# A change to a kernel

A Trainium2 kernel in raw Bass. Each change is traced through the code before it is run; then its result is given, and at the end why.

## The inputs

From the reference program:

~~~python
D_MODEL = 1024
BATCH = 1
SEQ = 256
DEPTH = 1
GRID_W = 64
N_META = 16
EPS = 1e-6
NA_HEADS = 8
NA_HEAD_DIM = 64
NA_WIDTH = NA_HEADS * NA_HEAD_DIM
NA_WIN_H = 8
NA_WIN_W = 16
HG_HEADS = 4
HG_DK = 128
HG_DV = 128
HG_KDIM = HG_HEADS * HG_DK
HG_VDIM = HG_HEADS * HG_DV
HG_CHUNK = 16
D_FF = 4 * D_MODEL
IN_SPLIT = (NA_WIDTH, NA_WIDTH, NA_WIDTH,
            HG_KDIM, HG_KDIM, HG_KDIM, HG_VDIM, HG_VDIM,
            D_MODEL, D_MODEL)
IN_COLS = sum(IN_SPLIT)
DEPTH_2 = 2
CHUNK = 64
POOL_WINDOWS = (2, 4, 8, 16)
POOL_GROUP = D_MODEL // 4
POOL_WIDTH = 4 * POOL_GROUP
SGU_LEN = 128
SGU_HEAD_DIM = 128
SGU_WIDTH = D_MODEL
SGU_HEADS = SGU_WIDTH // SGU_HEAD_DIM
GLA_HEADS = 4
GLA_KW = D_MODEL // 2
GLA_VW = D_MODEL
GLA_DK = GLA_KW // GLA_HEADS
GLA_DV = GLA_VW // GLA_HEADS
GLA_RANK = 16
GLA_TAU = 16.0
SB_HEAD_DIM = 128
SB_WIDTH = D_MODEL
SB_HEADS = SB_WIDTH // SB_HEAD_DIM
SB_QBLOCK = 128
EVEN_IN = sum(EVEN_SIZES)
ODD_IN = sum(ODD_SIZES)
N_ODD = DEPTH_2 // 2
def setup_inputs(seed=0):
    out = dict(first_inputs(seed))
    for name, value in second_inputs(seed + 1).items():
        if name != "x":
            out[name + "_2"] = value
    return out
def setup_inputs(seed=0):
    import zlib
    import numpy as np
    out = dict(_drawn_inputs(seed))
    spreads = {}
    factors = {'hg_norm': 3.026,
     'na_rpb': 6.484,
     'hg_lb_logits': 3.232,
     'pool_scale_2': 4.539,
     'sgu_norm_g_2': 8.0,
     'sgu_b_2': 3.517,
     'gla_gate_b_2': 7.006,
     'gla_norm_g_2': 8.0}
    for name, (base, spread) in spreads.items():
        noise = np.random.default_rng([zlib.crc32(name.encode()), seed]).standard_normal(out[name].shape)
        drawn = base * np.exp(spread * noise) if base else spread * noise
        out[name] = __import__('jax').numpy.asarray(drawn.astype(out[name].dtype))
    for name, factor in factors.items():
        out[name] = (out[name] * factor).astype(out[name].dtype)
    return out
~~~

## The kernel

This version passes the check below. Parts that the changes do not touch are left out, as marked.

~~~python
from contextlib import ExitStack
import numpy as np
import concourse.bass as bass
from concourse import mybir
F32 = mybir.dt.float32
F32R = mybir.dt.float32r
U8 = mybir.dt.uint8
ALU = mybir.AluOpType
ACT = mybir.ActivationFunctionType
AX = mybir.AxisListType
EPS = 1e-6
NRAW = 6
# ... lines 13 to 23 left out
CCOLS = {}
for _n, _w in [("ident", 128), ("ones", 128), ("negones", 128), ("neguc", 128), ("strict", 128), ("negsb", 128),
               ("m64", 64), ("cinv", 64), ("tril", 128)]:
    CCOLS[_n] = (sum(w for _, w in CCOLS.values()), _w)
NCST = sum(w for _, w in CCOLS.values())
# ... lines 29 to 32 left out
def plan():
    out = []
    def mat(name, c0, c1, k0=0, nk=8, w=256, two=False):
        n = 1024 // w
        for i, q in in_order((c1 - c0) // w, nk // n, two):
            out.append(("m", name, k0 + n * q, n, c0 + w * i, w))
# ... lines 39 to 80 left out
    for n, u in enumerate(out):
# ... lines 82 to 91 left out
SHARED = {"gla_act": ("la", "decay", "glr", "go_ln", "go_rs", "go_sq"),
# ... lines 93 to 97 left out
          "breaking_dve": ("sb_l", "sb_masked", "sb_plus", "sb_sum"),
# ... lines 99 to 114 left out
    def up(self, name, *events):
        key = SHARE.get(name, name)
        assert self.by.setdefault(key, self.owner) == self.owner, name
        self.n[key] = self.last[name] = self.n.get(key, 0) + 1
        for ev in events:
            assert not self.known or self.value[name, ev] == self.n[key], (name, ev)
            self.value[name, ev] = self.n[key]
        return self.of(name), 1
    def at(self, name, event):
        return self.of(name), self.value[name, event] if self.known else self.value.get((name, event), 1)
# ... lines 125 to 128 left out
class Idle:
    def does(self, *a, **k):
        return self
    wait_ge = then_inc = dma_start = matmul = transpose = activation = copy = mul = preload_act_table_set = does
    copy_predicated = memset = reciprocal = scalar_tensor_tensor = tensor_copy = does
    tensor_reduce = tensor_scalar = tensor_tensor = tensor_tensor_scan = does
class Engine:
    def __init__(self, real):
        self.real, self.reached = real, {}
    def wait_ge(self, sem, value):
        if self.reached.get(sem.name, 0) < value:
            self.reached[sem.name] = value
            self.real.wait_ge(sem, value)
    def dma_start(self, *a, **k):
        return self.real.dma_start(*a, **k)
    def matmul(self, *a, **k):
        return self.real.matmul(*a, **k)
# ... lines 146 to 149 left out
    def copy(self, *a, **k):
        return self.real.copy(*a, **k)
# ... lines 152 to 157 left out
    def memset(self, *a, **k):
        return self.real.memset(*a, **k)
# ... lines 160 to 169 left out
    def tensor_tensor(self, *a, **k):
        return self.real.tensor_tensor(*a, **k)
    def tensor_tensor_scan(self, *a, **k):
        return self.real.tensor_tensor_scan(*a, **k)
class Walk:
# ... lines 175 to 190 left out
    def tiles(self, label, name, c0, c1, start, unit, leave, k0=0, nk=8, width=256, t0=0):
        nb, kn = width // 128, 8 if width == 128 else 4
        for n, q in in_order((c1 - c0) // width, nk // kn, label in BY_TURNS):
# ... lines 194 to 196 left out
            j = self.unit_of[name, k0 + kn * q, c0 + width * n]
# ... lines 198 to 204 left out
    def rows(self, label, name, c0, c1, start, unit, leave):
        width = min(512, c1 - c0)
        kn = 1024 // width
        for col in range(c0, c1, width):
            start(col - c0)
            for q in range(0, 8, kn):
                j = self.unit_of[name, q, col]
                self.feed(j)
                unit(j, q, kn, width, col - c0)
# ... lines 214 to 216 left out
            leave(col - c0)
            self.left.add((label, col - c0))
# ... lines 219 to 229 left out
def in_turn(*runs):
    runs = list(runs)
    while runs:
        for r in list(runs):
            try:
                next(r)
            except StopIteration:
                runs.remove(r)
                continue
# ... lines 239 to 241 left out
def build(nc, ws, par, cst, msk, xt, xk, biasd, negwd, late, bsd, wtd, crd, out):
    items = plan()
    mats = [i for i, it in enumerate(items) if it[0] == "m"]
    last_ada = max(i for i, it in enumerate(items) if it[0] == "a")
    unit_of = {(items[i][1], items[i][2], items[i][4]): j for j, i in enumerate(mats)}
    with ExitStack() as ctx:
        def sbt(stack, name, shape, dt=F32):
            return stack.enter_context(nc.sbuf_tensor(name, shape, dt))
        def sem(name):
            return ctx.enter_context(nc.semaphore(name))
        c = Counts(sem)
        up, at, now = c.up, c.at, c.now
# ... lines 254 to 261 left out
        B0s = [sbt(ctx, f"B0{n}", [128, 2112], F32R) for n in "hl"]
# ... lines 263 to 265 left out
        C = sbt(ctx, "C", [128, NCST])
# ... lines 267 to 282 left out
        XU = [sbt(pxu, f"XU{n}", [128, 8, 320], F32R) for n in "hl"]
# ... lines 284 to 316 left out
        Xl = [sbt(phg, f"Xl{i}", [128, 2, 256]) for i in range(2)]
# ... lines 318 to 323 left out
        oS = [Xl[i // 2][:, i % 2, :] for i in range(4)]
# ... lines 325 to 328 left out
        B1s = [sbt(ph2, f"B1{n}", [128, 2112], F32R) for n in "hl"]
# ... lines 330 to 380 left out
        dl = sbt(pgl, "dl", [128, 4, 4])
        oG = [flat(z[:, 2 * i:2 * i + 2, :]) for z in (A2, A3) for i in range(2)]
        pgl.close()
        psb = ExitStack()
# ... lines 385 to 390 stand in the diff
        banks = [ctx.enter_context(nc.psum_tensor(f"bank{i}", [128, 512], F32)) for i in range(8)]
        bank_of = {}
        def bk(*key):
            return banks[bank_of[key]] if c.known or key in bank_of else banks[0]
# ... lines 395 to 406 left out
        def cst_(name, n=None):
            a, w = CCOLS[name]
            return C[:, a:a + (n or w)]
# ... lines 410 to 414 left out
        raw_sem = [sem(f"raw{i}") for i in range(NRAW)]
        x_sem = [sem(f"l_x{i}") for i in range(4)]
        one = {n: sem("l_" + n) for n in ("cst", "par", "crow", "bias", "negw", "h", "msk", "wT", "bS", "late", "w0", "out")}
        def landed(i):
            return raw_sem[i % NRAW], 16 * (i // NRAW + 1)
# ... lines 420 to 422 left out
        def slot(i):
            return raw[:, i % NRAW, :]
        def streams(j):
            _, name, _, _, col, _ = items[mats[j]]
            return any(name == n and c0 <= col < c1 for n, c0, c1 in (
# ... lines 428 to 461 left out
        def u_parts(g):
            return (B0, XA)[g % 2]
        def sync_program(e):
            c.start("sp")
# ... lines 466 to 471 stand in the diff
                if i == 4:
                    e.dma_start(C[:, :], cst).then_inc(one["cst"], 16)
                if i == mats[even0 + AHEAD] + NRAW:
                    e.wait_ge(*at("x2_low", 7))
                    e.wait_ge(*at("x2_high", 7))
                    e.dma_start(wT[:, :, :], wtd).then_inc(one["wT"], 16)
                    e.dma_start(bS[:, :, :], bsd).then_inc(one["bS"], 16)
                if i >= NRAW:
                    if items[i - NRAW][0] == "m":
                        e.wait_ge(*low_at(mats.index(i - NRAW)))
                    else:
                        e.wait_ge(*at("ada", i - NRAW))
                        if i - NRAW == last_ada:
                            e.dma_start(crow[:, :], late).then_inc(one["late"], 16)
                e.dma_start(slot(i), ws[i]).then_inc(raw_sem[i % NRAW], 16)
            for g in range(4):
                e.wait_ge(*at("out", g))
                e.dma_start(out[:, 2 * g:2 * g + 2, :], wide(gc, g)).then_inc(one["out"], 16)
            e.wait_ge(one["out"], 64)
        def tensor_program(e):
# ... lines 492 to 497 left out
            class Banks:
                def __init__(self, base):
                    self.base, self.freed, self.i = base, [()] * 4, 0
                def take(self, *key):
# ... lines 502 to 509 left out
                    return banks[self.base + n]
# ... lines 511 to 513 left out
            def three(dst, a, b, first, last, low_first):
                for n, (i, j) in enumerate([(1, 0), (0, 0), (0, 1)] if low_first else [(0, 1), (0, 0), (1, 0)]):
                    m = e.matmul(dst, a[i], b[j], start=first and n == 0, stop=last and n == 2)
                return m
            def three_wide(dst, a, b, first, last):
                width = dst.shape[1]
                for n, (i, j) in enumerate([(0, 1), (0, 0), (1, 0)]):
# ... lines 521 to 531 left out
            def t_tiles(label, name, c0, c1, X, ready, freed, k0=0, nk=8, n0=0, n1=256, width=256, xk=0, t0=0,
                        ring_of=lambda t: main):
                if label not in ALONE:
                    t_pairs(label, name, c0, c1, X, ready, freed, main, k0, t0, None, nk, n0, xk)
# ... lines 536 to 539 left out
                def unit(j, q, kn, tiles):
# ... lines 541 to 544 left out
                    hi, lo = (x.rearrange("p (k n) -> p k n", n=width) for x in half(j))
                    todo = [(k, b, t) for k in range(kn) for b, t in enumerate(tiles)]
                    if label == "oo2":
                        todo.sort(key=lambda z: z[1])
                    for k, b, t in todo:
# ... lines 550 to 555 left out
                        m = three(bk(label, t)[:, 0:n1 - n0], (hi[:, k, s], lo[:, k, s]),
# ... lines 557 to 564 left out
                w.tiles(label, name, c0, c1, start, unit, leave, k0, nk, width, t0)
# ... lines 566 to 568 left out
            def t_pairs(label, name, c0, c1, X, ready, freed, ring, k0=0, t0=0, group=None, nk=8, n0=0, xk=0):
# ... lines 570 to 575 left out
                def unit(j, q, kn, tiles):
                    e.wait_ge(*low_at(j))
                    hi, lo = (x.rearrange("p (k n) -> p k n", n=256) for x in half(j))
                    for k in range(4):
                        for event in ready(xk + q + k):
                            e.wait_ge(*at(*event))
                        for b, t in enumerate(tiles):
                            s = slice(128 * b, 128 * b + 128)
                            m = three(of(tile(label, t)), (hi[:, k, s], lo[:, k, s]),
# ... lines 585 to 590 left out
                w.tiles(label, name, c0, c1, start, unit, leave, k0, nk, t0=t0)
            def t_rows(label, name, c0, c1, X, ready, freed, tokens):
# ... lines 593 to 595 left out
                def unit(j, q, kn, width, col):
                    e.wait_ge(*low_at(j))
                    hi, lo = (x.rearrange("p (k n) -> p k n", n=width) for x in half(j))
                    for b, (t0, t1) in enumerate(tokens):
                        for k in range(kn):
# ... lines 601 to 603 left out
                            if t0 == META2:
                                e.wait_ge(*at("meta2", 0))
                                m = two_wide(bk(label, col, b)[0:t1 - t0, 0:width], XAh[:, q + k, t0:t1],
                                             (lo[:, k, :], hi[:, k, :]), q + k == 0, last)
                            else:
                                m = three_wide(bk(label, col, b)[0:t1 - t0, 0:width],
                                               (X[0][:, q + k, t0:t1], X[1][:, q + k, t0:t1]),
                                               (hi[:, k, :], lo[:, k, :]), q + k == 0, last)
# ... lines 612 to 617 left out
                w.rows(label, name, c0, c1, start, unit, leave)
            def square_sum(site, k, *freed):
# ... lines 620 to 622 left out
                e.wait_ge(one["cst"], 16)
                e.matmul(bk("sums", site)[:, 0:256], cst_("ones"),
# ... lines 625 to 628 left out
            def square_sums(site, last, *freed, todo=((5,), (6, 7))):
                todo = list(todo)
                def go():
# ... lines 632 to 634 left out
                sums.append(go)
# ... lines 636 to 641 left out
                return lambda k: (("xa_high", (site, k)), ("xa_low", (site, k)))
            X, XM = XA, (XAh, XAl)
            units = []
            def mean_squares():
# ... lines 646 to 651 stand in the diff
                    e.matmul(ps[:, 0:272], cst_("ones"), sq[0][:, :], start=True, stop=True).then_inc(
                        *up("sums", ("mix", 7)))
                    side.give(("sums", "mix"), ("rs", "mix"))
            sums.append(mean_squares)
# ... lines 656 to 659 left out
            def attention():
                for s in range(10):
# ... lines 662 to 672 left out
                    if 1 <= s <= 8:
                        S, ps = sP[(s - 1) % 3], side.take("turn", s - 1)
                        e.wait_ge(*at("prob", s - 1))
                        e.wait_ge(one["cst"], 16)
                        e.transpose(ps[:, 0:128], S[:, 0:128], cst_("ident"))
                        e.transpose(ps[0:112, 256:384], S[:, 64:176], cst_("ident"))
                        e.transpose(ps[0:112, 384:512], S[:, 208:320], cst_("ident"))
                        e.transpose(ps[:, 128:256], S[:, 288:416], cst_("ident")).then_inc(*up("turn", s - 1))
# ... lines 681 to 703 left out
            for b, t in enumerate((0, 144, 64)):
                m = e.matmul(ps[:, 2 * b:2 * b + 2], rsK[:, t:t + 128], cst_("ident", 2), start=True, stop=True)
# ... lines 706 to 714 left out
            def recurrence():
                yield
                def levels(g):
                    for b in LEVELS:
# ... lines 719 to 729 left out
                                m = e.matmul(ps[0:32, 256 * hh:256 * hh + 256], Hm[:, 2 * g + hh, :],
                                             ff[:, 2 * g + hh, :], start=True, stop=True)
                            side.give(("level", g, b), ("at_meta", g))
# ... lines 733 to 743 stand in the diff
                for hh in range(4):
                    ps = side.take("ro", hh)
                    e.wait_ge(*at("at_diag", (hh // 2, 64)))
# ... lines 747 to 758 left out
                    e.matmul(bk("rsum", hh // 2)[:, 256 * (hh % 2):256 * (hh % 2) + 256], cst_("ones"),
# ... lines 760 to 782 left out
            def up_tiles(g, c0, c1, t0=0):
                t_pairs(f"up{g}", "w_up", 1024 * g + c0, 1024 * g + c1, B1, unnormed("mlp"),
# ... lines 785 to 805 left out
            def pool_product(n):
                j = unit_of["pool_w", 4 * n, 0]
                e.wait_ge(*low_at(j))
                hi, lo = (x.rearrange("p (k n) -> p k n", n=256) for x in half(j))
                for t in range(4 * n, 4 * n + 4):
# ... lines 811 to 813 left out
                    for k in range(2):
# ... lines 815 to 817 left out
                        m = three(tile("pw", t), (hi[:, kk, s], lo[:, kk, s]),
# ... lines 819 to 850 left out
            def odd_first():
                for step in range(1, 12):
                    if step == 6:
                        for g in range(2):
                            ps = side.take("lr", g)
                            e.wait_ge(*at("glr", 0))
                            e.wait_ge(one["late"], 16)
# ... lines 858 to 864 left out
            def go_sum(hh):
# ... lines 866 to 868 left out
                e.matmul(bk("gsum", hh // 2)[:, 256 * (hh % 2):256 * (hh % 2) + 256], cst_("ones"),
                         sq_of("go", (hh, 0))[:, 0:256], start=True, stop=True).then_inc(*up("go_sum", hh))
            def gla():
                for _ in range(5):
                    yield
                for hh in range(4):
# ... lines 875 to 891 left out
                    ps = side.take("go", hh)
# ... lines 893 to 900 left out
                    m.then_inc(*up("go", hh))
                    side.give(("go", hh), ("go_copy", hh))
# ... lines 903 to 935 left out
            def breaking(hh):
# ... lines 937 to 940 left out
                e.wait_ge(*at("sb_k", hh))
                e.matmul(ps[:, 0:256], kk[:, j, 0:128], qq[:, j, :], start=True, stop=True)
                e.matmul(ps[:, 256:384], kk[:, j, 128:256], qq[:, j, 128:256], start=True,
                         stop=True).then_inc(*up("sz", hh))
# ... lines 945 to 954 stand in the diff
                e.wait_ge(*at("sb_w", hh))
                e.wait_ge(*at("sb_v", (p, 1)))
                e.matmul(ps[:, 0:256], vv[:, 0, 128 * j:128 * j + 128], zs[hh % 3][:, 0:256], start=True, stop=False)
                e.matmul(ps[:, 128:256], vv[:, 1, 128 * j:128 * j + 128], zs[hh % 3][:, 256:384], start=False,
# ... lines 959 to 973 left out
            for label, c0, c1 in (("oo1", 0, 768), ("oo2", 768, 1024)):
                t_tiles(label, "odd_out", c0, c1, (B1h, B1l), lambda k: [("yb1_high", k), ("yb1_low", k)],
                        lambda t: [("h_oo", (1, t))], k0=8, t0=c0 // 128)
            for k in (6, 7):
                square_sum("out", k, ("rs", "out"))
        def scalar_program(e):
# ... lines 980 to 986 left out
            def feed_for(j):
                for i, u, it in feed.until(j + 1 + LEAD):
                    if it[0] == "m":
# ... lines 990 to 992 left out
                        if u == 0:
                            e.copy(half(u)[0][:, 512:1024], slot(i)[:, 512:1024]).then_inc(*up("high", u))
                        else:
                            e.copy(half(u)[0], slot(i)).then_inc(*up("high", u))
# ... lines 997 to 1012 left out
            def tiles(label, name, c0, c1, leave, **k):
                w.tiles(label, name, c0, c1, nothing, nothing, leave, **k)
# ... lines 1015 to 1026 left out
            def to(label, dst, name, event, scale=None, n=256):
                def leave(ts):
                    for t in ts:
                        e.wait_ge(*at("mm", (label, t)))
                        if scale is None:
                            e.copy(dst(t), tile(label, t, n)).then_inc(*up(name, event(t)))
# ... lines 1033 to 1048 left out
            def rsqrt(site, ps, N, after, rs=rsB):
                e.wait_ge(*at(*after))
# ... lines 1051 to 1057 left out
            def shift_high(dst, layer):
                e.copy(dst[:, :, 256:258], bc(adaT[:, layer, 0:8], [[1, 8], [0, 2]])).then_inc(
                    *up("shift_high", layer))
            def shifted_high(site, layer, k):
                e.wait_ge(*at("xn", (site, k)))
                e.wait_ge(*at("mm", xa_end[site]))
                e.activation(XAh[:, k, 16:272], va[k % 3], ACT.Identity, bias=adaT[:, layer, k:k + 1]).then_inc(
                    *up("xa_high", (site, k)))
# ... lines 1066 to 1073 stand in the diff
                e.wait_ge(x_sem[k // 2], 16)
                e.activation(XUh[:, k, 0:272], hK[:, k, :], ACT.Identity, scale=par_("norm_mix", k)).then_inc(
                    *up("xu_high", ("mix", k)))
                if k == 0:
                    e.wait_ge(one["w0"], 16)
                    e.copy(half(0)[0][:, 0:512], slot(0)[:, 0:512]).then_inc(*up("first_high", 0))
# ... lines 1080 to 1090 left out
            e.dma_start(h[:, :, :], xt).then_inc(one["h"], 16)
            e.dma_start(bias[:, :, :], biasd).then_inc(one["bias"], 16)
            e.dma_start(negw[:, :], negwd).then_inc(one["negw"], 16)
            def scaled():
                for _ in range(8):
                    yield
                for k in range(8):
                    e.wait_ge(*at("xn", ("mix", k)))
                    e.copy(XAh[:, k, 0:272], vt_of("mix", k)[:, :]).then_inc(*up("xa_high", ("mix", k)))
# ... lines 1100 to 1109 left out
            def attention():
                for s in range(10):
# ... lines 1112 to 1119 left out
                    if 1 <= s <= 8:
# ... lines 1121 to 1125 left out
                        e.copy(PT[hh % 2][:, :], ps[:, 0:256])
                        e.copy(PTm[hh % 2][:, :], ps[0:112, 256:512]).then_inc(*up("turned", hh))
                        yield
                    if s >= 2:
                        if s % 2:
                            p = s // 2 - 1
                            e.wait_ge(*at("pv", s - 2))
                            e.copy(by_eights(B0h[:, p, :]), eights(bk("pv", p)[:, 0:256])).then_inc(*up("na_high", p))
# ... lines 1134 to 1140 left out
            def meta_rows(label, N, M):
                def leave(col):
                    for b in range(3):
                        d, n = (M[:, :], 32) if b == 0 else (N[:, b - 1, :], 128)
                        e.wait_ge(*at("mm", (label, col, b)))
                        e.copy(d, bk(label, col, b)[0:n, :]).then_inc(*up(label, (col, b)))
                return leave
            def rows(label, name, c0, c1, leave):
                w.rows(label, name, c0, c1, nothing, nothing, leave)
            w.side[:] = [in_turn(scaling, attention())]
            w.steps = 2
            e.dma_start(crow[:, :], crd).then_inc(one["crow"], 16)
            e.wait_ge(*at("rcol_turn", 0))
            e.copy(rcol[:, :], bk("rcol")[:, 0:6]).then_inc(*up("rcol", 0))
# ... lines 1155 to 1166 left out
            e.dma_start(m32, msk).then_inc(one["msk"], 16)
            e.wait_ge(one["crow"], 16)
            e.activation(flat(gna[:, 0:4, :]), crow[:, :], ACT.Tanh, scale=0.5).then_inc(*up("par", "c"))
            def recurrence():
                yield
                def levels(g):
                    e.wait_ge(*at("gates", ("zb", 2 * g + 1)))
                    e.copy(SF[g][:, :, :], wide(ff, g))
                    e.copy(EP[g][:, :, :], wide(fb, g)).then_inc(*up("factors", g))
                    F_, B_, KF, KB = (wide(z, g) for z in (ff, fb, kf, kb))
                    last = None
                    for b in LEVELS:
                        if 0 < b < 256:
                            fh, bh, kfh, kbh, xh, yh = (halves(z, b) for z in (
                                F_, B_, KF, KB, Xl[g][:, :, :], Yl[g][:, :, :]))
# ... lines 1182 to 1188 left out
                            e.copy(yh[1], fh[1]).then_inc(*up("xy", (g, b, 0)))
                            e.copy(yh[0], bh[0]).then_inc(*up("xy", (g, b, 1)))
                            e.copy(xh[0], kfh[0]).then_inc(*up("xy", (g, b, 2)))
                            e.copy(xh[1], kbh[1]).then_inc(*up("xy", (g, b, 3)))
                        last = b
                        yield
                        if b == 128:
                            e.wait_ge(*at("level", (g, b)))
                            e.copy(scores(b, g), bk("level", g, b)[:, :].rearrange(
                                "p (h t c) -> p h t c", h=2, t=2)).then_inc(*up("at_off", g))
                        elif b == 256:
                            e.wait_ge(*at("level", (g, b)))
                            e.copy(ATm[:, 2 * g:2 * g + 2, :],
# ... lines 1202 to 1221 left out
                for hh in range(4):
                    e.wait_ge(*at("ro_gated", hh))
                    e.copy(B0h[:, 4 + hh, 0:256], oS[hh]).then_inc(*up("hg_high", hh))
# ... lines 1225 to 1228 left out
            def g20(ts):
                for t in ts:
                    if t < 4:
                        thr.give(tanh_of("g20", t, tile("g20", t), ("g", t)), ("silu", ("g", t)))
                        continue
# ... lines 1234 to 1241 left out
            def mixed(ts):
                for t in ts:
                    e.wait_ge(*at("mixed", t))
                    e.wait_ge(*at("mm", xa_end["x2"]))
                    e.copy(XAh[:, t, 16:272], gna[:, t, :]).then_inc(*up("x2_high", t))
# ... lines 1247 to 1255 left out
            def up_to(label, g):
                def leave(ts):
# ... lines 1258 to 1263 left out
                    for t in ts:
# ... lines 1265 to 1270 left out
                        e.copy(u_parts(g)[0][:, t, 0:256], u2[m][:, :]).then_inc(*up("u_high", (g, t)))
# ... lines 1272 to 1322 left out
            def pool_side():
                for g in range(4):
                    for _ in range(3 + g // 2):
                        yield
                    for n in range(2):
                        e.wait_ge(*at("pf", g))
                        e.wait_ge(*at("mm", b_end["p"]))
                        e.copy(B1h[:, 2 * g + n, 0:256], pf[g % 2][:, n, :]).then_inc(*up("p_high", 2 * g + n))
            w.side.append(pool_side())
            def straight(label, dst):
                def leave(col):
                    for b in range(2):
                        e.wait_ge(*at("mm", (label, col, b)))
                        e.copy(dst(col, b), bk(label, col, b)[:, :]).then_inc(*up(label, (col, b)))
# ... lines 1337 to 1360 left out
            def pool_product(n):
                feed_for(unit_of["pool_w", 4 * n, 0])
                for t in range(4 * n, 4 * n + 4):
                    e.wait_ge(*at("ya0", t))
                    e.wait_ge(*at("mm", b_end["ya0"]))
                    e.copy(B0h[:, t, 0:256], vt_of("ya0", t)[:, 0:256]).then_inc(*up("ya0_high", t))
# ... lines 1367 to 1371 left out
            def yb0_high(t):
                e.wait_ge(*at("yb0", t))
                e.wait_ge(*at("mm", b_end["yb0"]))
                e.copy(B1h[:, t, 0:256], vt_of("yb0", t)[:, 0:256]).then_inc(*up("yb0_high", t))
# ... lines 1376 to 1427 left out
            def gla():
# ... lines 1429 to 1448 left out
                for hh in range(4):
# ... lines 1450 to 1452 left out
                    for v in range(2):
# ... lines 1454 to 1456 left out
                        sq_at["go", (hh, v)] = ns[v]
# ... lines 1458 to 1471 left out
                for j in range(8):
# ... lines 1473 to 1476 left out
                    e.copy(B0h[:, j, 0:256], oG[j // 2][:, 256 * (j % 2):256 * (j % 2) + 256]).then_inc(
# ... lines 1478 to 1483 left out
            rows("gv", "odd_in", 1024, 2048, straight("gv", lambda col, b: gv[:, b, col:col + 512]))
            table(EXP_SET)
            w.steps = 2
            tiles("gcd", "odd_in", 5136, 7184, silu("gcd"))
# ... lines 1488 to 1493 stand in the diff
                if hh >= 3:
                    e.wait_ge(*at("sov", hh - 3))
# ... lines 1496 to 1507 stand in the diff
                yield
                late_high(hh)
                yield
            def late_high(hh):
                e.wait_ge(*at("yb1", hh))
                e.wait_ge(*at("mm", b_end["yb1"]))
                e.copy(B1h[:, hh, 0:256], vt_of("yb1", hh)[:, 0:256]).then_inc(*up("yb1_high", hh))
            for p in range(4):
# ... lines 1516 to 1524 left out
                def sb_rows(col):
                    for b in range(2):
                        e.wait_ge(*at("mm", (f"sv{p}", 0, b)))
                        e.copy(vv[:, b, :], bk(f"sv{p}", 0, b)[:, 0:256]).then_inc(*up("sb_v", (p, b)))
                if p == 0:
                    e.wait_ge(*at("go", 3))
# ... lines 1531 to 1546 left out
        def vector_program(e):
            c.start("dve")
            feed = Feed(items)
            def feed_for(j):
                for i, u, it in feed.until(j + 1 + AHEAD):
                    if it[0] == "m":
                        e.wait_ge(*at("high", u))
                        hi, lo = half(u)
                        c = slice(512 if u == 0 else 0, 1024)
                        e.tensor_tensor(lo[:, c], slot(i)[:, c], hi[:, c].bitcast(F32), ALU.subtract).then_inc(
                            *up("low", u))
                        if it[5] == 128:
                            hi, lo = (z.rearrange("p (k n) -> p k n", n=128)[:, :, 16:32] for z in (hi, lo))
                            e.wait_ge(*now("low"))
                            e.tensor_copy(hi, lo).then_inc(*up("beside", 0))
                        continue
# ... lines 1563 to 1565 left out
                    e.scalar_tensor_tensor(slot(i), slot(i), 0.5, crow[:, :], ALU.mult, ALU.mult,
# ... lines 1567 to 1588 left out
            def low(dst, v, high, name, event):
                e.wait_ge(*at(*high))
                e.tensor_tensor(dst[1], v, dst[0].bitcast(F32), ALU.subtract).then_inc(*up(name, event))
            def unnormed_low(site, dst, k, gain):
                e.wait_ge(*at("xu_high", (site, k)))
                e.scalar_tensor_tensor(dst[1][:, k, 0:256], h[:, k, 16:272], gain, dst[0][:, k, 0:256].bitcast(F32),
                                       ALU.mult, ALU.subtract).then_inc(*up("xu_low", (site, k)))
            def shift_low(dst, layer):
                e.wait_ge(*at("shift_high", layer))
                e.tensor_tensor(dst[1][:, :, 256:258], bc(adaT[:, layer, 0:8], [[1, 8], [0, 2]]),
                                dst[0][:, :, 256:258].bitcast(F32), ALU.subtract).then_inc(*up("shift_low", layer))
            def shifted_tokens(site, layer, gain, rs, step):
                def low_of(k):
                    e.wait_ge(*at("xa_high", (site, k)))
                    e.scalar_tensor_tensor(XAl[:, k, 16:272], va[k % 3], adaT[:, layer, k:k + 1],
                                           XAh[:, k, 16:272].bitcast(F32), ALU.add, ALU.subtract).then_inc(
# ... lines 1605 to 1616 left out
                        low_of(k - 1)
                    if k == 7:
                        low_of(7)
            def times_norm(label, t, dst, rs):
# ... lines 1621 to 1626 stand in the diff
                e.wait_ge(*at("xu_high", ("mix", k)))
                e.scalar_tensor_tensor(XUl[:, k, 0:272], hK[:, k, :], par_("norm_mix", k), XUh[:, k, 0:272].bitcast(F32),
                                       ALU.mult, ALU.subtract).then_inc(*up("xu_low", ("mix", k)))
                if k == 0:
                    e.wait_ge(*at("first_high", 0))
                    hi, lo = half(0)
                    e.tensor_tensor(lo[:, 0:512], slot(0)[:, 0:512], hi[:, 0:512].bitcast(F32), ALU.subtract).then_inc(
# ... lines 1634 to 1648 left out
            def scaled():
# ... lines 1650 to 1652 left out
                for k in range(8):
# ... lines 1654 to 1658 left out
                    e.wait_ge(one["h"], 16)
# ... lines 1660 to 1671 left out
            def tiles(label, name, c0, c1, leave, **k):
                w.tiles(label, name, c0, c1, nothing, nothing, leave, **k)
            def rows(label, name, c0, c1):
                w.rows(label, name, c0, c1, nothing, nothing, nothing)
# ... lines 1676 to 1705 left out
            for i in (1, 2):
                e.tensor_tensor(LB[i], lb4[:, :, i - 1, :], LB[0], ALU.subtract).then_inc(*up("lb", ("diff", i)))
# ... lines 1708 to 1720 left out
            def attention():
                def mask(hh):
                    e.wait_ge(one["bias"], 16)
                    e.wait_ge(one["negw"], 16)
# ... lines 1725 to 1730 left out
                for s in range(10):
# ... lines 1732 to 1750 left out
                    if s >= 2:
                        yield
                        if s % 2:
                            p = s // 2 - 1
                            e.wait_ge(*at("na_high", p))
                            e.tensor_tensor(by_eights(B0l[:, p, :]), eights(bk("pv", p)[:, 0:256]),
                                            by_eights(B0h[:, p, :].bitcast(F32)), ALU.subtract).then_inc(
# ... lines 1758 to 1780 left out
            e.wait_ge(one["msk"], 16)
# ... lines 1782 to 1785 left out
            def recurrence():
                yield
                def levels(g):
# ... lines 1789 to 1791 left out
                    for b in LEVELS:
                        if b == 0:
                            e.tensor_tensor(Xl[g][:, :, :], KF, KB, ALU.add).then_inc(*up("xl", g))
# ... lines 1795 to 1811 left out
                        if b > 64:
                            continue
# ... lines 1814 to 1885 left out
            def up_low(g):
                def leave(ts):
                    for t in ts:
                        hi, lo = u_parts(g)
                        low((hi[:, t, 0:256], lo[:, t, 0:256]), u2_of(g, t)[:, :], ("u_high", (g, t)), "u_low", (g, t))
# ... lines 1891 to 1929 left out
            def pool_side():
                for g in range(4):
# ... lines 1932 to 1938 left out
                    e.scalar_tensor_tensor(p[:, :, :], cur[:, :, 16:272], 1.0 / (2 << g), src[:, :, 16:272], ALU.mult,
                                           ALU.subtract).then_inc(*up("pf_s", (g, 0)))
                    e.wait_ge(*now("pf_s"))
                    e.tensor_tensor(p[:, :, 0:16], cur[:, :, 16:32],
                                    bc(cst_("cinv")[:, 16 * g:16 * g + 16], [[0, 2], [1, 16]]), ALU.mult).then_inc(
                                        *up("pf_s", (g, 1)))
                    e.wait_ge(*now("pf_s"))
                    e.tensor_tensor(p[:, :, 0:16], p[:, :, 0:16], src[:, :, 16:32], ALU.subtract).then_inc(
# ... lines 1947 to 1952 left out
            e.wait_ge(one["wT"], 16)
            e.tensor_tensor(wT[:, :, :], wT[:, :, :], bc(cst_("tril"), [[0, 8], [1, 128]]), ALU.mult).then_inc(
# ... lines 1955 to 1958 left out
            def late(name, j, n):
                hi, lo = (B0, B1)[n]
                low((hi[:, j, 0:256], lo[:, j, 0:256]), vt_of(name, j)[:, 0:256], (name + "_high", j),
                    name + "_low", j)
            def sgu():
                for hh in range(8):
                    e.wait_ge(*at("sgu", hh))
                    e.wait_ge(one["bS"], 16)
# ... lines 1967 to 2065 left out
            def log_decay(g):
# ... lines 2067 to 2069 left out
                e.tensor_tensor(x, flat(wide(A1, g)), x, ALU.subtract).then_inc(*up("log_a", g))
                e.wait_ge(*now("log_a"))
                e.wait_ge(one["late"], 16)
                e.tensor_tensor_scan(y, anew, x, 0.0, ALU.mult, ALU.add).then_inc(
                    *up("scan", g))
            def gla():
                a1, a2, q, k, ki = ([flat(wide(x, g)) for g in range(2)] for x in (A1, A2, gq, gk, KI))
                def queries(g):
# ... lines 2078 to 2080 left out
                    e.tensor_tensor(wide(A2, g).rearrange("p h (c t) -> p (h c) t", t=64), ends,
                                    wide(A3, g).rearrange("p h (c t) -> p (h c) t", t=64), ALU.subtract).then_inc(
# ... lines 2083 to 2103 left out
                for hh in range(4):
# ... lines 2105 to 2107 left out
                    if hh >= 2:
                        e.wait_ge(*at("go", hh - 2))
                    for po in (0, 64):
                        dst = A[po:po + 64, :].rearrange("p (a c) -> p a c", c=64)[:, po // 64::4, :]
                        e.tensor_tensor(dst, ps[po:po + 64, 0:128].rearrange("p (a c) -> p a c", c=64),
                                        bc(cst_("m64")[po:po + 64, :], [[0, 2], [1, 64]]), ALU.mult)
# ... lines 2114 to 2118 left out
                    e.wait_ge(*at("go", hh))
                    e.tensor_copy(oG[hh], bk("go", hh)[:, :]).then_inc(*up("go_copy", hh))
# ... lines 2121 to 2149 left out
            def breaking(hh):
                z, l = zs[hh % 3], sl[hh % 3]
                e.wait_ge(*at("sb_s", (hh, 2)))
                e.scalar_tensor_tensor(l[:, :], z[:, :], 0.0, l[:, :], ALU.max, ALU.add).then_inc(*up("sb_plus", hh))
# ... lines 2154 to 2159 stand in the diff
                dz = z[:, :].rearrange("p (a c) -> p a c", c=128)[:, 0::2, :]
                e.wait_ge(*now("sb_sum"))
                e.tensor_tensor(dz, dz, bc(cst_("negsb"), [[0, 2], [1, 128]]), ALU.add).then_inc(*up("sb_masked", hh))
                yield
# ... lines 2164 to 2196 left out
        def gpsimd_program(e):
            c.start("pool")
            w = Walk(unit_of, nothing, nothing)
            def tiles(label, name, c0, c1, leave=nothing, **k):
                w.tiles(label, name, c0, c1, nothing, nothing, leave, **k)
            def rows(label, name, c0, c1):
                w.rows(label, name, c0, c1, nothing, nothing, nothing)
# ... lines 2204 to 2314 left out
            for n, z in enumerate((aP, s1, s2)):
# ... lines 2316 to 2346 left out
            def gla():
# ... lines 2348 to 2368 left out
                for hh in range(4):
                    yield
                    yield
                    a, b = (sq_of("go", (hh, v))[:, 0:256] for v in range(2))
# ... lines 2373 to 2431 left out
def constants():
# ... lines 2433 to 2436 left out
    c["negones"] = -np.ones((128, 128))
    c["neguc"] = -(i[:, None] >= i[None, :]).astype(float)
# ... lines 2439 to 2444 left out
    cst = np.concatenate([c[n] for n in CCOLS], axis=1).astype(np.float32)
# ... lines 2446 to 2450 left out
def kernel(**inputs):
# ... lines 2452 to 2459 left out
    ws = np.empty((len(items), 128, 1024), np.float32)
    for n, it in enumerate(items):
        if it[0] == "m":
            _, name, k, nk, c, w = it
            ws[n] = mats[name][128 * k:128 * (k + nk), c:c + w].reshape(nk, 128, w).transpose(1, 0, 2).reshape(128, -1)
        else:
            _, layer, t = it
            ws[n] = x["ada_w_2"][layer, :, 128 * t:128 * t + 128].T
    low_rank = ws[items.index(("m", "odd_in", 0, 8, 2048, 128))].reshape(128, 8, 128)
# ... lines 2469 to 2485 left out
    for b in range(2):
        for j, key in enumerate(keys[b]):
# ... lines 2488 to 2498 left out
    arrays = {"ws": ws, "par": par, "cst": cst, "msk": msk, "xt": xt, "xk": xt[:, :, own], "bias": bias, "negw": negw, "late": late,
# ... lines 2500 to 2509 left out
~~~

## The check

Each version is built for the chip and then run in the instruction-level simulator with its race detector on. The run must end, and the outputs must be finite and agree with the reference within bounds. A version can fail by a data race, a semaphore race, a deadlock, NaN or inf, wrong values, a read of memory that it has not written, or a refusal by the build. The simulator fills memory that was never written with NaN and refuses most reads of bytes that still belong to an earlier tile. The race detector takes semaphore waits and drains, with what follows from them, as order. Queue order serves between TensorE's matmuls and transposes, except in the row-tile case below; on another engine it does not order a compute instruction's write after an earlier compute instruction's read, whatever the distance. It also counts as data races, when nothing orders them, two engines on one PSUM bank and 32-partition quadrant, reads included; two matmuls from different row tiles of one tiling mode into one bank and quadrant; and two Pool instructions in which different Q7 cores both read or both write the same 16 partitions, the cores being counted from each operand's start partition. A wait on an engine's compute instruction covers its earlier compute instructions. Most reads of SBUF or PSUM bytes last written under another tensor's name are refused, padding included.

## Change 1, to the kernel above

~~~diff
--- before.py
+++ after.py
@@ -385,6 +385,9 @@
         kqv = [[sbt(psb, f"{n}{i}", [128, 2, 256]) for n in ("sq_", "sk_", "sv_")] for i in range(3)]
         zs = [sbt(psb, f"zs{i}", [128, 384]) for i in range(3)]
         sl = [sbt(psb, f"sl{i}", [128, 384]) for i in range(3)]
+        neg = sbt(psb, "neg", [128, 256], F32R)
+        sbt(psb, "slpad", [128, 48])
+        slp = [[sbt(psb, f"sl{n}{i}", [128, 384], F32R) for n in "hl"] for i in range(2)]
         psb.close()
         pho.close()
         ph2.close()
@@ -466,6 +469,9 @@
             e.dma_start(P[:, :], par).then_inc(one["par"], 16)
             for n in range(3):
                 e.dma_start(hK[:, 2 * n:2 * n + 2, :], xk[:, 2 * n:2 * n + 2, :]).then_inc(x_sem[n], 16)
+                if n == 0:
+                    e.dma_start(slot(0)[:, 0:512], ws[0][:, 0:512]).then_inc(one["w0"], 16)
+                    e.dma_start(slot(0)[:, 512:1024], ws[0][:, 512:1024]).then_inc(raw_sem[0], 16)
             for i in range(1, len(items)):
                 if i == 2:
                     e.dma_start(hK[:, 6:8, :], xk[:, 6:8, :]).then_inc(x_sem[3], 16)
@@ -646,6 +652,7 @@
                 units.append(0)
                 if len(units) == 3:
                     sums.clear()
+                    e.wait_ge(*at("cleared", 3))
                     ps = side.take("sums", "mix")
                     e.wait_ge(one["cst"], 16)
                     e.wait_ge(*at("sq_sum", 6))
@@ -733,11 +740,17 @@
                         else:
                             for hh in range(2):
                                 y = q_[:, 2 * g + hh, :] if b == 0 else Yl[g][:, hh, :]
+                                if b == 128:
+                                    for t in range(2):
+                                        c0, so, to = 256 * hh + 128 * t, 128 * t, 128 - 128 * t
+                                        m = e.matmul(ps[:, c0:c0 + 128], Xl[g][:, hh, so:so + 128],
+                                                     y[:, to:to + 128], start=True, stop=True)
+                                    continue
                                 for t in range(2):
-                                    c0 = 256 * hh + 128 * t
-                                    so, to = ((0, 128) if t == 0 else (128, 0)) if b == 128 else (128 * t, 128 * t)
-                                    m = e.matmul(ps[:, c0:c0 + 128], Xl[g][:, hh, so:so + 128], y[:, to:to + 128],
-                                                 start=True, stop=True)
+                                    for z in (0, 64):
+                                        so, to = 128 * t + z, 128 * t + (64 - z if b == 64 else z)
+                                        m = e.matmul(ps[z:z + 64, 256 * hh + to:256 * hh + to + 64],
+                                                     Xl[g][:, hh, so:so + 64], y[:, to:to + 64], start=True, stop=True)
                             side.give(("level", g, b), ("at_off", g) if b == 128 else ("at_diag", (g, b)))
                         m.then_inc(*up("level", (g, b)))
                 yield from in_turn(levels(0), levels(1))
@@ -945,10 +958,15 @@
                 side.give(("sz", hh), ("sb_z", hh))
                 yield
                 ps = side.take("after", hh)
-                e.wait_ge(*at("sb_l", hh))
-                e.matmul(ps[:, 0:384], cst_("neguc"), sl[hh % 3][:, :], start=True, stop=False)
-                e.matmul(ps[:, 128:256], cst_("negones"), sl[hh % 3][:, 256:384], start=False,
-                         stop=True).then_inc(*up("after", hh))
+                e.wait_ge(*at("sb_high", hh))
+                e.wait_ge(*at("sb_low", hh))
+                e.wait_ge(*at("neg", 0))
+                hi, lo = slp[hh % 2]
+                for n, part in enumerate((lo, hi)):
+                    e.matmul(ps[:, 0:384], neg[:, 128:256], part[:, :], start=n == 0, stop=False)
+                    m = e.matmul(ps[:, 128:256], neg[:, 0:128], part[:, 256:384], start=False,
+                                 stop=n == 1)
+                m.then_inc(*up("after", hh))
                 side.give(("after", hh), ("sb_sum", hh))
                 yield
                 ps = side.take("sov", hh)
@@ -1066,8 +1084,6 @@
             def shifted(label, t, dst, name):
                 e.wait_ge(*at(label + "_scaled", t))
                 e.activation(dst, dst, ACT.Identity, bias=shc[:, t:t + 1]).then_inc(*up(name, t))
-            e.dma_start(slot(0)[:, 0:512], ws[0][:, 0:512]).then_inc(one["w0"], 16)
-            e.dma_start(slot(0)[:, 512:1024], ws[0][:, 512:1024]).then_inc(raw_sem[0], 16)
             table(LN_SET)
             e.wait_ge(one["par"], 16)
             for k in range(8):
@@ -1488,6 +1504,8 @@
             w.drain()
             w.steps = 1
             table(LN_SET)
+            e.wait_ge(*at("go", 3))
+            e.copy(neg[:, :], C[:, CCOLS["negones"][0]:CCOLS["neguc"][0] + 128]).then_inc(*up("neg", 0))
             def breaking(hh):
                 z, l = zs[hh % 3], sl[hh % 3]
                 e.wait_ge(*at("sz", hh))
@@ -1496,12 +1514,16 @@
                 e.copy(z[:, :], bk("sz", hh)[:, 0:384]).then_inc(*up("sb_z", hh))
                 e.wait_ge(*now("sb_z"))
                 if hh >= 3:
-                    e.wait_ge(*at("after", hh - 3))
+                    e.wait_ge(*at("sb_low", hh - 3))
                 e.activation(l[:, :], z[:, :], ACT.Abs).then_inc(*up("sb_s", (hh, 0)))
                 e.wait_ge(*now("sb_s"))
                 e.activation(l[:, :], l[:, :], ACT.Exp, scale=-1.0).then_inc(*up("sb_s", (hh, 1)))
                 e.wait_ge(*now("sb_s"))
                 e.activation(l[:, :], l[:, :], ACT.Ln, bias=1.0).then_inc(*up("sb_s", (hh, 2)))
+                e.wait_ge(*at("sb_l", hh))
+                if hh >= 2:
+                    e.wait_ge(*at("after", hh - 2))
+                e.copy(slp[hh % 2][0][:, :], l[:, :]).then_inc(*up("sb_high", hh))
                 yield
                 e.wait_ge(*at("sb_masked", hh))
                 e.activation(z[:, :], z[:, :], ACT.Exp).then_inc(*up("sb_w", hh))
@@ -1621,6 +1643,8 @@
                 e.wait_ge(*at("mm", (label, t)))
                 e.tensor_copy(shc[:, t:t + 1], bk(label, t)[:, 256:257])
                 e.tensor_tensor(dst, bk(label, t)[:, 0:256], rs, ALU.mult).then_inc(*up(label + "_scaled", t))
+            for n in range(4):
+                e.memset(banks[4 + n][:, :], 0.0).then_inc(*up("cleared", n))
             e.wait_ge(one["par"], 16)
             for k in range(8):
                 e.wait_ge(x_sem[k // 2], 16)
@@ -2154,6 +2178,9 @@
                 e.wait_ge(*now("sb_plus"))
                 dg = l[:, :].rearrange("p (a c) -> p a c", c=128)[:, 0::2, :]
                 e.tensor_tensor(dg, dg, bc(cst_("strict"), [[0, 2], [1, 128]]), ALU.mult).then_inc(*up("sb_l", hh))
+                hi, lo = slp[hh % 2]
+                e.wait_ge(*at("sb_high", hh))
+                e.tensor_tensor(lo[:, :], l[:, :], hi[:, :].bitcast(F32), ALU.subtract).then_inc(*up("sb_low", hh))
                 yield
                 e.wait_ge(*at("after", hh))
                 e.tensor_tensor(z[:, :], bk("after", hh)[:, 0:384], z[:, :], ALU.add).then_inc(*up("sb_sum", hh))
~~~

### Trace

**Step 1. The diff, hunk by hunk.**
- Allocation in `psb`: adds `neg` (256 F32R, 1024 B), `slpad` (192 B, never accessed) and `slp`, two pairs of 384 F32R (6144 B).
- Sync: issues both halves of `slot(0)`, signalling `w0` and `raw_sem[0]`.
- Tensor `mean_squares`: adds a wait on `cleared` 3.
- Tensor `levels`: b=128 is unchanged in effect. Other b below 256 now write 64x64 blocks of `ps`.
- Tensor `breaking`: four F32R matmuls from `neg` and `slp` replace two fp32 ones.
- Scalar: loses the two `slot(0)` loads, gains the `neg` copy, changes the reuse wait on `sl`, and adds `sb_high`.
- Vector: four memsets of banks 4 to 7, and `sb_low`.

**Step 2. Moved load.** The bytes and increments are unchanged: `one["w0"]` reaches 16 from half one and `raw_sem[0]` reaches 16 from half two. Scalar still executes `e.wait_ge(one["w0"], 16)` before copying columns 0:512. The next DMA into slot 0 is item NRAW, issued after sync waits for the low or `ada` of item 0. The Sync queue may issue DMAs, and separate semaphores mean the two halves cannot fill each other's count. This is sound.

**Step 3. Block geometry in `levels`.** Take b=64, t=0. For z=0: so=0, to=64, output partitions 0:64, columns 64:128. For z=64: so=64, to=0, partitions 64:128, columns 0:64. With t=1, z=64: so=192, to=128. These are the cross pairs of 64 within each 128 block. For b=32 or b=0, to=128t+z, so the diagonal 64 blocks are written. Pairs at levels below 64 never leave a 64 block, so all useful values are produced. The old b=128 pairs (so 0, to 128) and (128, 0) are reproduced by `to = 128 - 128 * t`.

**Step 4. Matmul legality.** K is 128, so there is one row tile. M is 64 at start partition 0 or 64, both allowed column starts. `start=True` clears bits on the written quadrants of the bank, and no group there accumulates, so cleared bits of neighbours are harmless. The last `m` is hh=1, t=1, z=64, and the Trainium skill's page on the tensor engine states that matmuls complete in program order, so its increment covers the others.

**Step 5. The quarters no longer written.** Does the reader meet NaN? At b≤64 half of each 128x128 block keeps what the bank held. The reader's lines are left out; it needs masked-out positions to be written and finite. Whole-bank memsets of banks 4 to 7 give every word a value first, and earlier tenants leave finite matmul results. A PSUM bank is one tensor under one name, so reading stale parts is not refused. If masking multiplies, finite times zero is zero; if it selects, stale values drop out.

**Step 6. Memset against TensorE.** `Banks` holds four banks from `base`; the construction lines are left out, but `banks[4 + n]` fits a side ring at 4. The printed first side use is `side.take("sums", "mix")`, now behind `e.wait_ge(*at("cleared", 3))`, count 4, after all four memsets. The memsets stand first in the vector program and wait on nothing, so no cycle arises. Later readers of these banks wait on TensorE events that follow this wait. An fp32 memset is a 4-byte PSUM write, which is legal.

**Step 7. Contents of `neg`.** `CCOLS` starts: ident 0, ones 128, negones 256, neguc 384. The copied slice is 256:512, 256 wide. Thus `neg[:, 0:128]` is negones and `neg[:, 128:256]` is neguc. The matmuls use 128:256 over all 384 columns and 0:128 for `part[:, 256:384]` into 128:256, matching the old operands.

**Step 8. Accumulation.** n=0 (lo): start on 0:384, then add on 128:256. n=1 (hi): both add, with the last stopping. All columns had their bits set by the first matmul. The sum is −U(lo+hi), and the constants are exact in F32R, so precision is retained by the split.

**Step 9. Ordering on `sl`.** At hh, vector signals `sb_l`, scalar waits for it and writes hi, and vector waits on `sb_high` before reading `l` and hi. That also orders vector's own in-place write of `l` before its read. At hh=3, scalar overwrites `sl[0]` after `sb_low` 0. Vector's last read is covered directly, and scalar's own read precedes `sb_high` 0, which vector awaited before `sb_low` 0. TensorE no longer reads `sl`, so dropping `after` there is covered.

**Step 10. Ordering on `slp`.** hh=2 rewrites pair 0. Scalar waits `after` 0, whose matmuls waited for both `sb_high` 0 and `sb_low` 0, so all readers of hi have ended. Vector writes lo at hh=2 after `sb_high` 2, hence after `after` 0 too. hh=7 against hh=5 is the same pattern.

**Step 11. Deadlock question.** Scalar stage 1 now blocks on `sb_l` hh, which needs `sb_s` (hh, 2), already issued above it. Vector then needs `sb_high` hh, which waits only `after` hh−2. `after` hh−1 uses the other pair and needs `sb_high` and `sb_low` of hh−1. The danger is vector placing a later stage of hh−1 before stage 1 of hh while scalar holds `sb_w` hh−1 behind this wait. The order lines are left out. With older stages run first on all engines, `sb_w` hh−1 precedes, and no cycle forms on the printed lines.

**Step 12. New bytes over old ones.** `psb` grows by 7360 B. Its region follows `pgl.close()`, so `neg` or `slp` may lie over GLA buffers. The `neg` copy waits `at("go", 3)`, the last TensorE read in GLA, and stands after `w.drain()`. Whether Pool, scalar or vector readers of the same bytes are also covered depends on unseen layouts. `slpad` looks like placement to avoid one such buffer. `neg` is fully written before TensorE's wait on `neg` 0, and each `slp` tile is fully written over 384 columns. A total cannot be formed.

**Step 13. Counters and names.** `cleared`, `neg`, `sb_high` and `sb_low` each have one owner. The wrappers `memset` and `copy` exist in both `Idle` and `Engine`.

**Step 14. Weighing.** No printed line gives a fault. The riskiest new access is the write to `neg` and `slp` over retired GLA memory, closed as far as printed by `e.wait_ge(*at("go", 3))`. After it come the partial `levels` writes, closed by the memsets and the `cleared` wait. The forecast is that the version passes, with a data race on reused bytes as the main remaining danger.

Verdict before the run: it passes the check (chance of passing: 75 in 100).

### Result

The version passed the check. It also gave the right result on a Trainium2 chip.

## Why change 1 passed

A near version read memory that it had not written, or went out of bounds:

~~~text
RuntimeError: Attempt to read data for psum tensor bank6 (id: 7) accessed memory that's partially uninitialized
~~~

From that version to this one:

~~~diff
--- before.py
+++ after.py
@@ -653,4 +653,5 @@
                 if len(units) == 3:
                     sums.clear()
+                    e.wait_ge(*at("cleared", 3))
                     ps = side.take("sums", "mix")
                     e.wait_ge(one["cst"], 16)
@@ -1643,4 +1644,6 @@
                 e.tensor_copy(shc[:, t:t + 1], bk(label, t)[:, 256:257])
                 e.tensor_tensor(dst, bk(label, t)[:, 0:256], rs, ALU.mult).then_inc(*up(label + "_scaled", t))
+            for n in range(4):
+                e.memset(banks[4 + n][:, :], 0.0).then_inc(*up("cleared", n))
             e.wait_ge(one["par"], 16)
             for k in range(8):
~~~

The delicate place is the block-wise level product. For b of 64 and below (b=128 is handled apart, b=256 is another branch), `ps[z:z + 64, 256 * hh + to:256 * hh + to + 64]` writes two of the four 64x64 blocks in each 128x128 block. The old loop wrote all four. The other half keeps whatever the bank held. If no instruction had ever written it, a reader of the full area meets unwritten PSUM. The check's own rule refuses that.

The near version lacks `e.memset(banks[4 + n][:, :], 0.0)` and the wait on `cleared`, and was refused with "psum tensor bank6 ... partially uninitialized". Bank 6 is `banks[4 + n]` at n=2, inside the memset set. The message names no reader. Likely it is the copy or mask that takes a level result at b of 64 or below, whose lines are left out.

The memsets give all 512 columns on all 128 partitions of banks 4 to 7 a value. `e.wait_ge(*at("cleared", 3))` requires four increments before `side.take("sums", "mix")`, so TensorE does not meet VectorE in one bank there. The memset without that wait was not run. Stale finite values in the unwritten blocks must still be masked or overwritten; that is not printed, but the values agreed with the reference and the chip result was right.

The trace in hindsight. The forecast was right. Step 5 decided it: half of each 128x128 block stays unwritten, and the memsets supply the first value. Step 6 closes the ordering. The near run confirms that unwritten words in bank 6 really are read.

Step 11 contains a false phrase: `sb_high` hh "waits only `after` hh−2". It also stands behind `e.wait_ge(*at("sb_l", hh))`, and `after` applies only for hh of 2 or more. Step 12 calls `at("go", 3)` the last TensorE read in GLA, but the printed `go_sum` also reads on TensorE, from `sq_of("go", (hh, 0))`; it sums squares of the `go` result, so `go_sum` 3 comes after `go` 3 and that wait does not cover it.

Step 5 rested on unseen reader lines, step 6 on the unseen `Banks` construction, step 11 on unseen stage order and step 12 on unseen layout. The pass settles for this program the masking, the absence of a deadlock and any reuse of retired GLA bytes by `neg` and `slp`. The role of `slpad` stays a guess.

To carry over. When a matmul product is narrowed to the useful blocks of a PSUM tile, check whether its reader still takes the whole tile, and find what first writes the skipped words and the wait that orders that write before TensorE uses the bank.
